# A change to a kernel

A Trainium2 kernel in raw Bass. Each change is traced through the code before it is run; then its result is given, and at the end why.

## The inputs

From the reference program:

~~~python
D_MODEL = 1024
BATCH = 1
SEQ = 2048
DEPTH = 1
DEC_BATCH = 1
DEC_SEQ = 64
PAST_LEN = 128
CHUNK = 64
ATTN_HEADS = 4
ATTN_HEAD_DIM = D_MODEL // 16
D_ATTN_QK = ATTN_HEADS * 2 * ATTN_HEAD_DIM
D_ATTN = ATTN_HEADS * 2 * ATTN_HEAD_DIM
REC_HEADS = 4
REC_KEY_DIM = D_MODEL // 8
REC_VAL_DIM = D_MODEL // 8
D_REC_K = REC_HEADS * REC_KEY_DIM
D_REC = REC_HEADS * REC_VAL_DIM
D_MIX = D_ATTN + D_REC
SPLIT_SIZES = (D_ATTN_QK, D_ATTN_QK, D_ATTN, D_ATTN, D_REC_K, D_REC_K, D_REC, D_REC)
PROJ_WIDTH = 2 * D_ATTN_QK + 2 * D_ATTN + 2 * D_REC_K + 2 * D_REC
Q_BLOCK = 128
EPS = 1e-6
ATTN_SCALE = ATTN_HEAD_DIM ** -0.5
kernel_name = 'hybrid_diffattn_hgrn2_streaming'
_drawn_inputs = setup_inputs
def setup_inputs(seed: int = 0) -> dict:
    key = jax.random.key(seed)
    ks = jax.random.split(key, 13)
    nrm = jax.random.normal
    f32 = jnp.float32
    return {
        'x_prompt': nrm(ks[0], (BATCH, SEQ, D_MODEL), f32),
        'x_sample': nrm(ks[1], (DEC_BATCH, DEC_SEQ, D_MODEL), f32),
        'cache_k': nrm(ks[2], (DEPTH, DEC_BATCH, PAST_LEN, ATTN_HEADS, 2 * ATTN_HEAD_DIM), f32),
        'cache_v': nrm(ks[3], (DEPTH, DEC_BATCH, PAST_LEN, ATTN_HEADS, 2 * ATTN_HEAD_DIM), f32),
        'state_h': 0.5 * nrm(ks[4], (DEPTH, DEC_BATCH, REC_HEADS, REC_KEY_DIM, REC_VAL_DIM), f32),
        'norm_g': 1.0 + 0.02 * nrm(ks[5], (DEPTH, D_MODEL), f32),
        'w_in': nrm(ks[6], (DEPTH, D_MODEL, PROJ_WIDTH), f32) * D_MODEL ** -0.5,
        'lambda_qk': 0.1 * nrm(ks[7], (DEPTH, 4, ATTN_HEAD_DIM), f32),
        'subln_g': 1.0 + 0.02 * nrm(ks[8], (DEPTH, 2 * ATTN_HEAD_DIM), f32),
        'rec_lb': 0.1 * nrm(ks[9], (DEPTH + 1, D_REC_K), f32),
        'rec_norm_g': 1.0 + 0.02 * nrm(ks[10], (DEPTH, REC_VAL_DIM), f32),
        'w_out': nrm(ks[11], (DEPTH, D_MIX, D_MODEL), f32) * D_MIX ** -0.5,
        'final_g': 1.0 + 0.02 * nrm(ks[12], (D_MODEL,), f32),
    }
def setup_inputs(seed=0):
    import zlib
    import numpy as np
    out = dict(_drawn_inputs(seed))
    spreads = {}
    factors = {}
    for name, (base, spread) in spreads.items():
        noise = np.random.default_rng([zlib.crc32(name.encode()), seed]).standard_normal(out[name].shape)
        drawn = base * np.exp(spread * noise) if base else spread * noise
        out[name] = jnp.asarray(drawn.astype(out[name].dtype))
    for name, factor in factors.items():
        out[name] = (out[name] * factor).astype(out[name].dtype)
    return out
~~~

## The kernel

This version passes the check below. Parts that the changes do not touch are left out, as marked.

~~~python
from contextlib import ExitStack
import numpy as np
import concourse.bass as bass
from concourse import mybir
P = 128
D_MODEL = 1024
SEQ = 2048
DEC = 64
PAST = 128
HEADS = 4
HD = 64
VD = 128
CHUNK = 64
KT = D_MODEL // P
PT = SEQ // P
NT = PT + 1
SAMPLE = NT - 1
# ... lines 18 to 33 left out
    return CACHE_SLOT * P, PAST + DEC
def chunks_of(t):
    k0, n = keys_of(t)
    return [(k0 + c, min(512, n - c), c) for c in range(0, n, 512)]
def blocks_of(t, c):
    k0, w, _ = chunks_of(t)[c]
# ... lines 40 to 50 stand in the diff
T_USES = NCH + 2 * NT + 1
# ... lines 52 to 58 stand in the diff
          rec_norm_g, w_out, final_g, y_prompt, y_sample, new_k_prompt, new_v_prompt, new_h_prompt,
          new_k_sample, new_v_sample, new_h_sample):
    f32, f32r, i32 = mybir.dt.float32, mybir.dt.float32r, mybir.dt.int32
    ALU, ACT, AX = mybir.AluOpType, mybir.ActivationFunctionType, mybir.AxisListType
    ctx = ExitStack()
    with ctx:
        def sb(name, shape, dt=f32):
            return ctx.enter_context(nc.sbuf_tensor(name, shape, dt))
        def ps(name):
            return ctx.enter_context(nc.psum_tensor(name, [P, 2, 512], f32))
        xs = nc.dram_tensor("xs", [NT, P, 2 * KT * P], f32).ap()
# ... lines 70 to 76 stand in the diff
        scores = sb("scores", [P, 2, SEQ])
        bias = sb("bias", [P, SEQ])
        at = sb("at", [P, 2, 512])
        qn = sb("qn", [P, 4, P])
        q2 = sb("q2", [P, 2, 2, P], f32r)
        kn = sb("kn", [P, 2, P])
# ... lines 83 to 98 left out
        causal = sb("causal", [P, NS - 1, P])
        st = sb("st", [P, P])
        kd = sb("kd", [P, P])
        state = sb("state", [P, P])
        state_s = sb("state_s", [P, P])
        mx = sb("mx", [P, 2, 2, P])
# ... lines 105 to 119 stand in the diff
        xn = vv[:, 0:2 * KT, :].rearrange("p (a k) c -> p a (k c)", a=2)
        kc = sb("kc", [P, 2, P])
        ident = sb("ident", [P, P])
        ones = sb("ones", [P, P])
        gains2 = sb("gains2", [P, 2, P])
        tables = (at[:, :, :].rearrange("p a c -> p (a c)").bitcast(i32), scores[:, 1, 1024:2048].bitcast(i32))
# ... lines 126 to 136 left out
        gn = sb("gn", [P, KT])
# ... lines 138 to 153 left out
        oar = ps("oar")
        PER = dict(
            w_hi_ready=2 * KT, w_freed=2 * (KT - 1), proj_b=NT, proj_done=NT, a_evac=NT, b_evac=NT, qk_nat=NT, qk_hi=NT + 1,
            pb_free=NT, z_ready=NT, gates=NT, rect_t=NT, qk_t=NT + 1,
            t_evac=T_USES, qk_done=2 * NCH, kscore_done=NT, qk_free=QK_USES, neg_max=NT, prob_ready=NT,
            combined=NCH, at_t=NCH, pv_done=NT, cum_ready=NT, dist_ready=NT, decay_ready=NT, k_decayed=NT,
# ... lines 160 to 166 stand in the diff
        PRIMED_BY = dict(gpsimd=("gates", "k_out0", "k_out1", "v_out", "mix_out0", "mix_out1", "h_out",
                                 "y_out0", "y_out1"),
                         vector=("a_evac", "pb_free", "fin_done", "qk_free", "fo_add"),
# ... lines 170 to 176 stand in the diff
            "masks_ready", "table_ready", "lam_dots", "lb_shifted", "setup_exp", "vec_setup", "pool_setup",
            "apart", "f0_t", "f0_hi", "f0_lo", "fo_t", "fo_hi", "fo_lo", "fo_mm", "fo_add", "fo_sq", "fo_rs", "fo_y"]}
        def need(eng, h, name, n):
            eng.wait_ge(S[name], h * PER[name] + (PRIME.get(name, 0) + n))
        def apart(eng):
            eng.sem_inc(S["apart"], 1)
# ... lines 183 to 217 left out
        def _(sp):
            def raw_load(weights, b, kt):
                place = raw_piece(weights, b, kt)
                if weights is None:
                    sp.dma_start(place, w_out[0, kt * P:(kt + 1) * P, 512 * b:512 * b + 512]
                                 ).then_inc(S[f"raw_in{b}{kt}"], 16)
                else:
                    rows = w_in[0, kt * P:(kt + 1) * P, :].rearrange("p (g h c) -> p g h c", g=8, h=HEADS)
                    sp.dma_start(place.rearrange("p (g c) -> p g c", g=4),
                                 rows[:, 4 * b:4 * b + 4, bass.ds(weights, 1), :].rearrange("p g o c -> p g (o c)")
                                 ).then_inc(S[f"raw_in{b}{kt}"], 16)
            def turned_load(t):
                if t > 1:
                    sp.wait_ge(S["x_lo"], t - 1)
                sp.dma_start(x_raw[t % 2], x_turned[t]).then_inc(S[f"xt_in{t % 2}"], 16)
            def rows_load(t):
# ... lines 234 to 236 left out
                if t < PT:
                    sp.dma_start(x_rows[t % 2], rows_of[t]).then_inc(name, 16)
                else:
                    sp.dma_start(x_rows[0][0:DEC, :], x_sample[0]).then_inc(name, 16)
# ... lines 241 to 248 left out
            sp.dma_start(gn[:, :], norm_turned[:, :]).then_inc(S["gains_in"], 16)
            turned_load(0)
            for kt in range(KT):
                raw_load(0, 1, kt)
            rows_load(0)
            for kt in range(KT):
                raw_load(0, 0, kt)
            turned_load(1)
            rows_load(1)
            with nc.allow_non_contiguous_dma(reason="small constants"):
                sp.dma_start(lamv[:, :, :].rearrange("p a d -> p (a d)"),
                             lambda_qk.rearrange("l a d -> l (a d)").to_broadcast([P, 4 * HD])
                             ).then_inc(S["const_in"], 16)
                sp.dma_start(gains2[:, 0, :], subln_g[0:1, :].to_broadcast([P, VD])).then_inc(S["const_in"], 16)
                sp.dma_start(gains2[:, 1, :], rec_norm_g[0:1, :].to_broadcast([P, VD])).then_inc(S["const_in"], 16)
                for r in range(2):
                    sp.dma_start(lbr[:, r, :], rec_lb[r].rearrange("(h d) -> d h", h=HEADS)
                                 ).then_inc(S["const_in"], 16)
            def mix_store(h, t):
                need(sp, h, "fin_done", t + 1)
                apart(sp)
                sp.dma_start(mix[t, :, :, bass.ds(h, 1), :].rearrange("p b o c -> p b (o c)"),
                             mx[:, t % 2, :, :]).then_inc(S[f"mix_out{t % 2}"], 16)
                if t == PT - 1:
                    sp.dma_start(new_h_prompt[0, 0, bass.ds(h, 1)].rearrange("o d v -> (o d) v"), state[:, :]
                                 ).then_inc(S["h_out"], 16)
            def sample_store(h):
                mix_store(h, SAMPLE)
                sp.dma_start(new_h_sample[0, 0, bass.ds(h, 1)].rearrange("o d v -> (o d) v"), state_s[:, :]
                             ).then_inc(S["hs_out"], 16)
            def load_heads(i, par):
                if not (isinstance(i, int) and i == 0):
                    sp.wait_ge(S["fo_t"], 2 * i + (par - 1))
                    apart(sp)
                sp.dma_start(heads_in[:, par, :],
                             mix[bass.ds(2 * i + par, 1)].rearrange("o p b h c -> (o p) (b h c)")
                             ).then_inc(S[f"mixin{par}"], 16)
            def head(h, last):
                def one_head(ap):
# ... lines 288 to 304 stand in the diff
                        sp.wait_ge(S[f"xs_out{t}"], 16 * XR_PER[t])
                    need(sp, h, "proj_done", done)
                    apart(sp)
                    x_load(t)
                for t in range(NT):
                    if first:
# ... lines 311 to 317 left out
                    elif 1 <= t and t + 2 < NT:
                        need(sp, h, "proj_done", t)
                        apart(sp)
                        x_load(t + 2)
                    if t == 3:
                        if first:
                            need(sp, h, "proj_done", 1)
                        else:
                            need(sp, h - 1, "pv_done", NT)
                            apart(sp)
                            sp.wait_ge(S["hs_out"], 16 * h)
                            apart(sp)
                            need(sp, h - 1, "qk_t", NT + 1)
                        for d in range(2):
                            sp.dma_start(kc[:, :, HD * d:HD * d + HD],
                                         one_head(cache_k[0, 0]).rearrange("t (m e) -> t m e", m=2)
                                         ).then_inc(S["cache_in"], 16)
# ... lines 335 to 346 stand in the diff
                        need(sp, h, "proj_done", SAMPLE)
                        need(sp, h, "mix_out0", 16 * (EVEN - 1))
# ... lines 349 to 357 stand in the diff
                    r0, n = (t * P, P) if t < PT else (0, DEC)
                    sp.dma_start(one_head(ko[0, 0, r0:r0 + n]), kn[0:n, t % 2, :]).then_inc(S[f"k_out{t % 2}"], 16)
                    sp.dma_start(one_head(vo[0, 0, r0:r0 + n]), vv[0:n, slot_of(t), :]).then_inc(S["v_out"], 16)
# ... lines 361 to 368 stand in the diff
                        sample_store(h - 1)
            head(0, False)
            for h in range(1, HEADS - 1):
                head(h, False)
            head(HEADS - 1, True)
# ... lines 374 to 376 left out
            def epi_store(i, par):
                sp.wait_ge(S["fo_y"], 2 * i + (par + 1))
                apart(sp)
# ... lines 380 to 386 left out
            sp.dma_start(gains[:, :], final_g.rearrange("(o d) -> o d", o=1).to_broadcast([P, D_MODEL])
                         ).then_inc(S["gains_in"], 16)
# ... lines 389 to 407 left out
            apart(sp)
            past(sp, "y_out1", 16 * ODD)
            apart(sp)
            need(sp, HEADS - 1, "k_out0", 16 * EVEN)
            apart(sp)
            need(sp, HEADS - 1, "k_out1", 16 * ODD)
            apart(sp)
            need(sp, HEADS - 1, "v_out", 16 * NT)
            apart(sp)
            need(sp, HEADS - 1, "h_out", 16)
            apart(sp)
            sp.wait_ge(S["hs_out"], 16 * HEADS)
            apart(sp)
        @block.tensor
        def _(pe):
# ... lines 423 to 425 left out
            def project(h, t, first):
                before = (h, t - 1) if t > 0 else None if first else (h - 1, SAMPLE)
                units = qk_units(before[1]) if before else []
                after = 2 if t > 0 else 4
                slot = t % XRING
                if first:
# ... lines 432 to 435 left out
                steps = [(b, kt) for b in (1, 0) for kt in range(KT)]
                for b, kt in steps:
                    if kt == 0:
                        need(pe, h, ("a_evac", "pb_free")[b], t)
                    if b == 0 and kt == 6:
                        transpose_recurrence(h, t, first)
                    if b == 0 and kt == 4 and t == SAMPLE and h == HEADS - 1:
                        first_transposes(0)
# ... lines 444 to 452 stand in the diff
                            last = mm(pab[:, b, :], x, w[:, kt, 512 * b:512 * b + 512],
                                      start=(kt == 0 and part == 0 and w is w_hi),
                                      stop=(kt == KT - 1 and part == 1))
                    if t == SAMPLE and kt < KT - 1:
                        last.then_inc(S["w_freed"], 1)
                    if b == 1 and kt >= 1:
                        for c, m in units[max(kt - after, 0):max(kt - after + 1, 0)]:
                            qk(*before, c, m)
                    if b == 0 and kt == 0:
                        for c, m in units[KT - after:]:
                            qk(*before, c, m)
                    if kt == KT - 1:
                        last.then_inc(S[("proj_done", "proj_b")[b]], 1)
            def rec_scores(h, t):
# ... lines 467 to 477 left out
                apart(pe)
                tr(oar[0:n, 1, 256:384], kl[:, 0, 0:n], ident[:, :]).then_inc(S["kd_t"], 1)
            def rec_output(h, t):
# ... lines 481 to 483 left out
                if t == SAMPLE:
                    need(pe, h, "cache_in", 64)
# ... lines 486 to 491 left out
            def attend(h, t, first, following):
                if t == SAMPLE:
                    need(pe, h, "cache_in", 64)
# ... lines 495 to 498 left out
                def transposes(c):
                    u = at_use(h, t, c)
                    need(pe, h, "t_evac", u - 1)
                    apart(pe)
                    need(pe, h, "combined", at_index[t, c] + 1)
                    apart(pe)
# ... lines 505 to 517 left out
                for c in range(len(chunks)):
# ... lines 519 to 522 left out
                    if c == len(chunks) - 1 and following:
                        transpose_qk(*following)
# ... lines 525 to 528 left out
            def transpose_recurrence(h, t, first):
# ... lines 530 to 535 left out
            def transpose_qk(h, t):
# ... lines 537 to 542 left out
                if t == SAMPLE:
                    u = t_use["cache", t]
                    need(pe, h, "t_evac", u - 1)
                    need(pe, h, "cache_in", 64)
# ... lines 547 to 561 left out
            def head(h, first):
                for t in range(NT):
                    project(h, t, first)
                    before = (h, t - 1) if t > 0 else None if first else (h - 1, SAMPLE)
                    if before:
                        attend(*before, first, (h, t))
# ... lines 568 to 578 left out
                last.then_inc(S[("f0_t", "fo_t")[part]], 1)
            def first_project():
                pe.wait_ge(S["fo_lo"], 1)
                need(pe, HEADS - 1, "a_evac", NT)
                for b, kt in [(b, kt) for b in (1, 0) for kt in range(KT)]:
                    if b == 0 and kt == 2:
# ... lines 585 to 593 stand in the diff
                                      start=(kt == 0 and part == 0 and w is w_hi),
                                      stop=(kt == KT - 1 and part == 1))
                    if b == 1 and kt in (4, 5):
                        qk(HEADS - 1, SAMPLE, 0, kt - 4)
                last.then_inc(S["fo_mm"], 1)
            def epi_transposes(i, par):
# ... lines 600 to 602 left out
                for kt in range(KT):
# ... lines 604 to 606 left out
            def epi_project(i, par):
# ... lines 608 to 610 left out
                for kt in range(KT):
                    for part in range(2):
                        x = xr[:, par, part, kt, :]
                        for w in ((w_hi, w_lo) if part == 0 else (w_hi,)):
                            for b in range(2):
                                last = mm(bank[:, b, :], x, w[:, kt, 512 * b:512 * b + 512],
                                          start=(kt == 0 and part == 0 and w is w_hi),
                                          stop=(kt == KT - 1 and part == 1))
# ... lines 619 to 636 left out
        def _(act):
# ... lines 638 to 640 left out
            def x_square(t):
                act.wait_ge(S[f"x_in{t % 2}"], 16 * (t // 2) + 16)
                F(x_rows[t % 2], x_rows[t % 2], ACT.Square, accum_out=xsq[:, t:t + 1]).then_inc(S["x_sq"], 1)
            def x_high(t):
# ... lines 645 to 647 left out
                F(xr[:, t % XRING, 0].rearrange("p k c -> p (k c)"), x_raw[t % 2], ACT.Copy).then_inc(S["x_hi"], 1)
            def split_weights(h, b, pieces):
                first = isinstance(h, int) and h < 0
                for kt in pieces:
                    if not first:
                        if kt < KT - 1:
# ... lines 654 to 661 stand in the diff
            act.wait_ge(S["gains_in"], 16)
            split_weights(-1, 1, range(KT))
            x_square(0)
            split_weights(-1, 0, range(KT))
            x_high(1)
            x_square(1)
# ... lines 668 to 753 left out
                if t > 0 or not (isinstance(h, int) and h == 0):
                    need(act, h, "k_decayed", t)
                    need(act, h, "q_decayed", t)
                F(xx[:, :, :], dd[:, :, :], ACT.Exp).then_inc(S["decay_ready"], 1)
            def head(h, first):
# ... lines 759 to 787 stand in the diff
                        copy_weights(*before, range(2, chunks))
# ... lines 789 to 798 stand in the diff
                act.wait_ge(S[("f0_t", "fo_t")[part]], 1)
                F(xr[:, 0, 0, 4 * part:4 * part + 4, :].rearrange("p k c -> p (k c)"), pab[:, 1, :], ACT.Copy
                  ).then_inc(S[("f0_hi", "fo_hi")[part]], 1)
            def epi_hi(i, par):
                act.wait_ge(S["fo_t"], 2 * i + (par + 1))
# ... lines 804 to 809 left out
            assert len(chunks_of(SAMPLE - 1)) == 4 and KT == 8
# ... lines 811 to 828 left out
        def _(dve):
# ... lines 830 to 832 left out
            setup = [0]
            def setup_link(ins):
                setup[0] += 1
                ins.then_inc(S["vec_setup"], 1)
                dve.wait_ge(S["vec_setup"], setup[0])
            def x_low(t):
                dve.wait_ge(S["x_hi"], t + 1)
                tt(xr[:, t % XRING, 1].rearrange("p k c -> p (k c)"), x_raw[t % 2],
                   xr[:, t % XRING, 0].rearrange("p k c -> p (k c)").bitcast(f32), ALU.subtract
                   ).then_inc(S["x_lo"], 1)
            def split_weights(h, b, pieces):
                for kt in pieces:
# ... lines 845 to 851 stand in the diff
                    low.then_inc(S["w_lo_vec"], 1)
# ... lines 853 to 860 stand in the diff
                v.tensor_tensor_reduce(out=nb[:, HD * j:HD * j + HD], in0=lamv[:, 2 * j, :], in1=lamv[:, 2 * j + 1, :], scale=1.0,
                                       scalar=0.0, op0=ALU.mult, op1=ALU.add, accum_out=lam[:, j:j + 1]
                                       ).then_inc(S["lam_dots"], 1)
            setup_link(tt(lb[:, :], lbr[:, 0, :], lbr[:, 1, :], ALU.max))
            for r in range(2):
                tt(lbw[:, r, :], lbr[:, r, :], lb[:, :], ALU.subtract).then_inc(S["lb_shifted"], 1)
            dve.wait_ge(S["setup_exp"], 2)
            setup_link(tt(lam[:, 4:5], lam[:, 3:4], lam[:, 2:3], ALU.subtract))
            setup_link(v.tensor_scalar_add(lam[:, 5:6], lam[:, 4:5], -LAM_INIT))
            setup_link(tt(lb[:, :], lbw[:, 2, :], lbw[:, 3, :], ALU.add))
            setup_link(v.reciprocal(oml[:, :], lb[:, :]))
            setup_link(tt(lb[:, :], lbw[:, 2, :], oml[:, :], ALU.mult))
            setup_link(tt(oml[:, :], lbw[:, 3, :], oml[:, :], ALU.mult))
            setup_link(ts(gains2[:, 0, :], gains2[:, 0, :], 1.0 - LAM_INIT, None, ALU.mult))
            chain = [0]
            def link(h, ins):
                chain[0] += 1
# ... lines 878 to 884 stand in the diff
                setup_link(last)
                setup_link(stt(bias[:, :], bias[:, :], -1.0, bias[:, :], ALU.mult, ALU.min))
                setup_link(v.memset(bias[0:CHUNK, SEQ - CHUNK:SEQ], MASKED))
            def head_start(h):
                if not (isinstance(h, int) and h == 0):
                    ts(bias[:, :], bias[:, :], 0.25, None, ALU.mult)
                v.tensor_copy(lbh[:, 0:1], lb[:, bass.ds(h, 1)])
                v.tensor_copy(lbh[:, 1:2], oml[:, bass.ds(h, 1)]).then_inc(S["head_set"], 1)
            def sum_scores(h, t):
                need(dve, h, "kscore_done", t + 1)
                for part, (a, b) in enumerate(((0, 4), (4, NS - 1))):
                    u = qk_use["rec", t, part]
                    tt(masked[:, a:b, :], qkb[:, u % 2, 0:P * (b - a)].rearrange("p (l c) -> p l c", c=P),
                       causal[:, a:b, :], ALU.mult).then_inc(S["qk_free"], 1)
# ... lines 899 to 914 left out
            def recurrence_columns(h, t):
# ... lines 916 to 919 left out
                stt(nb[:, :], pab[:, 1, 0:P], xrs[:, t:t + 1], rc[:, 0, :], ALU.mult, ALU.mult).then_inc(S["pb_free"], 1)
            def finish(h, t):
# ... lines 922 to 925 left out
                stt(mx[:, t % 2, 0, :], oar[:, 0, 0:P], rsa[:, 0:1], gate[:, a, 0, :], ALU.mult, ALU.mult)
                s = state if t < PT else state_s
                if t == 0:
                    need(dve, h, "h_out", 0)
                    v.tensor_copy(s[:, :], oar[:, 1, P:2 * P])
                else:
                    stt(s[:, :], s[:, :], total[:, a:a + 1], oar[:, 1, P:2 * P], ALU.mult, ALU.add)
                stt(mx[:, t % 2, 1, :], oar[:, 1, 0:P], rs[:, 1:2], gate[:, a, 1, :], ALU.mult, ALU.mult
                    ).then_inc(S["fin_done"], 1)
            def accumulate_decay(h, t):
                need(dve, h, "t_evac", rec_use(h, t) + 1)
                v.tensor_tensor_scan(dd[:, NX - 1, :], ones[:, :], lf[:, :], 0.0, ALU.mult, ALU.add
# ... lines 938 to 943 stand in the diff
                        u = qk_use["qk", t, c, m]
                        need(dve, h, "qk_done", qk_index[t, c, m] + 1)
                        if c > 0:
                            need(dve, h, "qk_free", u - 1)
                        apart(dve)
# ... lines 949 to 953 left out
                    if c == 0 and len(chunks) > 1:
                        finish(*before)
                    if c == 1:
                        apply_decay(h, t)
                need(dve, h, "qk_free", u + 1)
                ts(nmx[:, :], mxs[:, :, len(chunks) - 1], -SCALE, None, ALU.mult).then_inc(S["neg_max"], 1)
# ... lines 960 to 966 stand in the diff
                link(body, stt(cneg[:, :], sums[:, 0:1], rsum[:, 1:2], lam[:, 5:6], ALU.mult, ALU.mult))
                for _, w, off in chunks_of(t):
                    stt(scores[:, 0, off:off + w], scores[:, 1, off:off + w], cneg[:, 0:1], scores[:, 0, off:off + w],
                        ALU.mult, ALU.add).then_inc(S["combined"], 1)
            def apply_decay(h, t):
                at_last = P - 1 if t < PT else DEC - 1
                need(dve, h, "decay_ready", t + 1)
                v.tensor_copy(total[:, slot3(t):slot3(t) + 1], xx[:, NX - 1, at_last:at_last + 1])
                tt(kl[:, :, :], kt_[:, :].unsqueeze(1).to_broadcast([P, NS, P]), xx[:, 0:NS, :], ALU.mult
                   ).then_inc(S["k_decayed"], 1)
            def head(h, first):
                chain[0] = 0 if first else -2
                head_start(h)
                for t in range(NT):
                    before = (h, t - 1) if t > 0 else None if first else (h - 1, SAMPLE)
                    recurrence_columns(h, t)
                    if before:
                        sum_scores(*before)
                        combine(*before, h)
# ... lines 986 to 1007 stand in the diff
                dve.wait_ge(S[("f0_hi", "fo_hi")[part]], 1)
                blocks = slice(4 * part, 4 * part + 4)
                tt(xr[:, 0, 1, blocks, :].rearrange("p k c -> p (k c)"), pab[:, 1, :],
                   xr[:, 0, 0, blocks, :].rearrange("p k c -> p (k c)").bitcast(f32), ALU.subtract
                   ).then_inc(S[("f0_lo", "fo_lo")[part]], 1)
# ... lines 1013 to 1017 left out
            def epi_add(i, par):
                dve.wait_ge(S[f"rowsin{par}"], 16 * i + 16)
                apart(dve)
# ... lines 1021 to 1024 left out
            def epi_normalise(i, par):
                dve.wait_ge(S["fo_rs"], 2 * i + (par + 1))
                past(dve, f"y_out{par}", 16 * i)
                stt(xn[:, par, :], rows_in[:, par, :], trs[:, par:par + 1], gains[:, :],
                    ALU.mult, ALU.mult).then_inc(S["fo_y"], 1)
# ... lines 1030 to 1038 left out
            dve.wait_ge(S["gains_in"], 32)
# ... lines 1040 to 1054 left out
        def _(pool):
            g = nc.gpsimd
            prime(pool, "gpsimd")
            setup = [0]
            def setup_link(ins):
                setup[0] += 1
                ins.then_inc(S["pool_setup"], 1)
                pool.wait_ge(S["pool_setup"], setup[0])
            g.memset(half[:, :], -0.5)
            g.memset(ident[:, :], 0.0)
            setup_link(g.memset(causal[:, :, :], 1.0))
            g.affine_select(out=ident[:, :], in_=ident[:, :], compare_op=ALU.not_equal, fill=1.0, base=0,
                            pattern=[[-1, P]], channel_multiplier=1).then_inc(S["masks_ready"], 1)
            def x_scale(t):
                pool.wait_ge(S["x_sq"], t + 1)
                setup_link(g.tensor_scalar(xms[:, t:t + 1], xsq[:, t:t + 1], 1.0 / D_MODEL, EPS, ALU.mult, ALU.add))
                setup_link(g.tensor_tensor(xrs[:, t:t + 1], xms[:, t:t + 1], half[:, 0:1], ALU.pow))
                g.tensor_scalar(nrs[:, t:t + 1], xrs[:, t:t + 1], -1.0, None, ALU.mult).then_inc(S["x_rs"], 1)
            def row_scale(ready, signal, n, par):
                pool.wait_ge(S[ready], n)
                apart(pool)
                g.tensor_scalar(tms[:, par:par + 1], tsq[:, par:par + 1], 1.0 / D_MODEL, EPS, ALU.mult, ALU.add
                                ).then_inc(S[signal + "_mean"], 1)
                pool.wait_ge(S[signal + "_mean"], n)
                g.tensor_tensor(trs[:, par:par + 1], tms[:, par:par + 1], half[:, 0:1], ALU.pow
                                ).then_inc(S[signal], 1)
            def split_weights(h, b, pieces):
                for kt in pieces:
# ... lines 1083 to 1097 stand in the diff
                       channel_multiplier=2).then_inc(S["table_ready"], 1)
            def keep(out, pattern, base, step):
                return g.affine_select(out=out, in_=out, compare_op=ALU.is_ge, fill=0.0, base=base,
                                       pattern=pattern, channel_multiplier=step)
            for j, size in enumerate((BASE,) + tuple(2 * s for s in HALVES)):
                nblk = P // size
                out = causal[:, j, :].rearrange("p (b r) -> p b r", b=nblk)
                setup_link(keep(out, [[-size, nblk], [0, size]], 0, 1))
                if j == 0:
                    setup_link(keep(out, [[size, nblk], [1, size]], 0, -1))
                else:
                    setup_link(keep(out, [[size, nblk], [0, size]], size // 2 - 1, -1))
                    setup_link(keep(out, [[0, nblk], [1, size]], -(size // 2), 0))
# ... lines 1111 to 1115 left out
            def gates(h, t):
                need(pool, h, "z_ready", t + 1)
                link(h, g.tensor_tensor(zz[:, :, :], zz[:, :, :], ez[:, :, :], ALU.mult))
                g.tensor_tensor(gate[:, slot3(t), :, :], zz[:, :, :], gains2[:, :, :], ALU.mult).then_inc(S["gates"], 1)
            def apply_decay(h, t):
                need(pool, h, "decay_ready", t + 1)
                g.tensor_tensor(ql[:, :, :], qt[:, :].unsqueeze(1).to_broadcast([P, NS, P]), xx[:, NX - NS:NX, :],
                                ALU.mult).then_inc(S["q_decayed"], 1)
            def head_scales(h, t, body):
                need(pool, h, "sumsq", t + 1)
                apart(pool)
                link(body, g.tensor_scalar(ms[:, :], ssq[:, :], 1.0 / VD, EPS, ALU.mult, ALU.add))
                link(body, g.tensor_tensor(rs[:, :], ms[:, :], half[:, :], ALU.pow))
                g.tensor_tensor(rsa[:, :], rs[:, 0:1], rsum[:, 0:1], ALU.mult).then_inc(S["rs_ready"], 1)
# ... lines 1130 to 1144 left out
                g.tensor_tensor(dd[:, 0, 0:n], cum[:, n - 1:n].to_broadcast([P, n]), cum[:, 0:n], sub
                                ).then_inc(S["dist_ready"], 1)
            def head(h, first):
                chain[0] = 0 if first else -2
                for t in range(NT):
                    before = (h, t - 1) if t > 0 else None if first else (h - 1, SAMPLE)
# ... lines 1151 to 1166 stand in the diff
            head_scales(HEADS - 1, SAMPLE, HEADS - 1)
            assert chain[0] == PER["pool_chain"]
            with pool.Fori(0, PAIRS) as i:
                for par in range(2):
                    row_scale("fo_sq", "fo_rs", 2 * i + (par + 1), par)
            row_scale("fo_sq", "fo_rs", NT, 0)
_INS = ["x_turned", "norm_turned", "x_prompt", "x_sample", "cache_k", "cache_v", "state_h", "w_in", "lambda_qk", "subln_g", "rec_lb",
        "rec_norm_g", "w_out", "final_g"]
_OUTS = [(1, SEQ, D_MODEL), (1, DEC, D_MODEL), (1, 1, SEQ, HEADS, 2 * HD), (1, 1, SEQ, HEADS, VD),
         (1, 1, HEADS, VD, VD), (1, 1, DEC, HEADS, 2 * HD), (1, 1, DEC, HEADS, VD), (1, 1, HEADS, VD, VD)]
# ... lines 1177 to 1183 stand in the diff
    turned[PT, :, :, :DEC] = np.asarray(inputs["x_sample"])[0].reshape(DEC, KT, P).transpose(2, 1, 0)
    laid = dict(inputs, x_turned=turned.reshape(NT, P, KT * P),
                norm_turned=np.asarray(inputs["norm_g"])[0].reshape(KT, P).T)
    for name in _INS:
        a = np.ascontiguousarray(laid[name])
        arrays[f"in_{name}"] = a
# ... lines 1190 to 1195 left out
~~~

## The check

Each version is built for the chip and then run in the instruction-level simulator with its race detector on. The run must end, and the outputs must be finite and agree with the reference within bounds. A version can fail by a data race, a semaphore race, a deadlock, NaN or inf, wrong values, a read of memory that it has not written, or a refusal by the build. The simulator fills memory that was never written with NaN and refuses most reads of bytes that still belong to an earlier tile.

## Change 1, to the kernel above

~~~diff
--- before.py
+++ after.py
@@ -40,11 +40,18 @@
     return [(b, (k0 + b) // P, min(P, w - b)) for b in range(0, w, P)]
 def slot3(t):
     return 2 if t == SAMPLE else t % 2
-def lo_of(b, kt):
-    before = 0 if b else 1
+def lo_of(h, b, kt):
+    if h > 0:
+        name = "w_lo_pool" if b else "w_lo_vec"
+        return name, LO_FIRST[name] + (h - 1) * KT + kt + 1
+    ahead = 0 if b else 1
     if kt in LO_POOL:
-        return "w_lo_pool", before * len(LO_POOL) + LO_POOL.index(kt) + 1
-    return "w_lo_vec", before * (KT - len(LO_POOL)) + kt + 1 - sum(j < kt for j in LO_POOL)
+        return "w_lo_pool", ahead * len(LO_POOL) + LO_POOL.index(kt) + 1
+    return "w_lo_vec", ahead * (KT - len(LO_POOL)) + kt + 1 - sum(j < kt for j in LO_POOL)
+def scaled_of(h, b, kt):
+    if h == 1:
+        return (0 if b else KT) + kt + 1
+    return 2 * KT * (h - 1) + 2 * kt + (1 if b else 2)
 def hi_of(b, kt):
     return (0 if b else KT) + kt + 1
 NCH = sum(len(chunks_of(t)) for t in range(NT))
@@ -52,7 +59,7 @@
 QK_USES = 2 * NCH + 2 * NT
 XRING = 3
 LO_POOL = (2, 6)
-LO_PER = dict(w_lo_vec=2 * (KT - len(LO_POOL)), w_lo_pool=2 * len(LO_POOL))
+LO_FIRST = dict(w_lo_vec=2 * (KT - len(LO_POOL)), w_lo_pool=2 * len(LO_POOL))
 EVEN, ODD = (NT + 1) // 2, NT // 2
 PAIRS = PT // 2
 def build(nc, x_turned, norm_turned, x_prompt, x_sample, cache_k, cache_v, state_h, w_in, lambda_qk, subln_g, rec_lb,
@@ -70,7 +77,7 @@
         mix = nc.dram_tensor("mix", [NT, P, 2, HEADS, VD], f32).ap()
         w_hi = sb("w_hi", [P, KT, 1024], f32r)
         w_lo = sb("w_lo", [P, KT, 1024], f32r)
-        w_raw = sb("w_raw", [P, 4, 1024])
+        w_raw = sb("w_raw", [P, 8, 1024])
         xr = sb("xr", [P, XRING, 2, KT, P], f32r)
         kp = sb("kp", [P, 2, SLOTS * P], f32r)
         vv = sb("vv", [P, SLOTS, VD])
@@ -105,15 +112,15 @@
         junk = sb("junk", [P, 2 * P])
         junk_rows = (bias[:, D_MODEL:2 * D_MODEL],
                      dd[:, 0:8, :].rearrange("p a c -> p (a c)"))
-        x_raw = (w_raw[:, 0, :], w_raw[:, 1, :])
-        x_rows = (w_raw[:, 2, :], w_raw[:, 3, :])
+        x_raw = (w_raw[:, 4, :], w_raw[:, 5, :])
+        x_rows = (w_raw[:, 6, :], w_raw[:, 7, :])
         w_raw0 = ([scores[:, m, 1024 * a:1024 * a + 1024] for m in range(2) for a in range(2)]
                   + [vv[:, 8 * a:8 * a + 8, :].rearrange("p k c -> p (k c)") for a in range(2)]
                   + [bias[:, 1024 * a:1024 * a + 1024] for a in range(2)])
         w_halves = w_raw[:, :, :].rearrange("p s (a c) -> p (s a) c", a=2)
         def raw_piece(weights, b, kt):
             first = isinstance(weights, int) and weights == 0
-            return w_raw0[kt][:, 512 * b:512 * b + 512] if first else w_halves[:, kt, :]
+            return w_raw0[kt][:, 512 * b:512 * b + 512] if first else w_halves[:, KT * (1 - b) + kt, :]
         gains = bias[:, 0:D_MODEL]
         heads_in = xr[:, 2].rearrange("p a k c -> p a (k c)").bitcast(f32)
         rows_in = scores[:, :, SEQ - D_MODEL:SEQ]
@@ -160,7 +167,7 @@
             q_decayed=NT, kd_t=NT, kd_evac=NT, rec_acc=NT, rec_out=NT, sumsq=NT, rs_ready=NT, fin_done=NT,
             head_set=1, vec_chain=2 * NT, pool_chain=3 * NT, act_chain=3 * NT,
             k_out0=16 * EVEN, k_out1=16 * ODD, v_out=16 * NT, mix_out0=16 * EVEN, mix_out1=16 * ODD,
-            h_out=16, hs_out=16, cache_in=64, w_scaled=2 * len(LO_POOL), **LO_PER)
+            h_out=16, hs_out=16, cache_in=64)
         PRIME = dict(a_evac=1, pb_free=1, fin_done=1, qk_free=2, t_evac=2, gates=1,
                      k_out0=16, k_out1=16, v_out=16, mix_out0=16, mix_out1=16, h_out=16,
                      fo_mm=2, fo_add=2, y_out0=16, y_out1=16)
@@ -170,7 +177,7 @@
                          scalar=("t_evac",), tensor=("fo_mm",))
         assert sorted(PRIME) == sorted(sum(PRIMED_BY.values(), ()))
         S = {name: ctx.enter_context(nc.semaphore(name)) for name in list(PER) + [
-            "x_in0", "x_in1", "gains_in", "const_in", *(f"raw_in{b}{kt}" for b in range(2) for kt in range(KT)), "xs_out0",
+            "w_lo_vec", "w_lo_pool", "w_scaled", "x_in0", "x_in1", "gains_in", "const_in", *(f"raw_in{b}{kt}" for b in range(2) for kt in range(KT)), "xs_out0",
             "xs_out1", "xs_out2", "xr_in0", "xr_in1", "xr_in2", "y_out0", "y_out1", "mixin0", "mixin1",
             "rowsin0", "rowsin1",
             "xt_in0", "xt_in1", "x_sq", "x_rs", "x_hi", "x_lo", "fo_rs_mean",
@@ -288,17 +295,12 @@
                     return ap[:, bass.ds(h, 1), :].rearrange("t o d -> t (o d)")
                 first = isinstance(h, int) and h == 0
                 following = None if last else h + 1
-                def raw_ahead(kt):
+                def raw_ahead(b, kt):
                     if not first:
-                        name, n = lo_of(0, kt)
-                        need(sp, h, name, n)
+                        name, n = lo_of(h, b, kt)
+                        sp.wait_ge(S[name], n)
                         apart(sp)
-                    raw_load(following, 1, kt)
-                def raw_behind(kt):
-                    name, n = lo_of(1, kt)
-                    need(sp, h + 1, name, n)
-                    apart(sp)
-                    raw_load(following, 0, kt)
+                    raw_load(following, b, kt)
                 def ahead_load(h, done, t):
                     assert (done - 1) % XRING == t
                     if first:
@@ -335,12 +337,15 @@
                         sp.dma_start(vv[:, CACHE_SLOT, :], one_head(cache_v[0, 0])).then_inc(S["cache_in"], 16)
                         sp.dma_start(state_s[:, :], state_h[0, 0, bass.ds(h, 1)].rearrange("o d v -> (o d) v")
                                      ).then_inc(S["cache_in"], 16)
-                    if t == (SAMPLE - 1 if first else 2):
+                    if t == 2:
+                        for kt in range(KT):
+                            raw_ahead(1, kt)
+                    if t == (SAMPLE - 1 if first else 5):
                         if first:
                             sp.wait_ge(S["x_lo"], NT)
                             sp.wait_ge(S["x_sq"], NT)
                         for kt in range(KT):
-                            raw_ahead(kt)
+                            raw_ahead(0, kt)
                     if not last and t >= NT - 2:
                         ahead_load(h, t, 2 if t == NT - 2 else 0)
                     if t == SAMPLE and last:
@@ -349,9 +354,6 @@
                         load_heads(0, 0)
                         need(sp, h, "mix_out1", 16 * (ODD - 1))
                         load_heads(0, 1)
-                    if t == SAMPLE:
-                        for kt in range(2):
-                            raw_behind(kt)
                     need(sp, h, "a_evac", t + 1)
                     apart(sp)
                     ko, vo = (new_k_prompt, new_v_prompt) if t < PT else (new_k_sample, new_v_sample)
@@ -361,8 +363,6 @@
                     if t == SAMPLE:
                         if not last:
                             ahead_load(h, NT, 1)
-                        for kt in range(2, KT):
-                            raw_behind(kt)
                     if t > 0:
                         mix_store(h, t - 1)
                     elif not first:
@@ -444,9 +444,9 @@
                     if b == 0 and kt == 2 and before:
                         rec_scores(*before)
                     if t == 0:
-                        name, n = lo_of(b, kt)
+                        name, n = lo_of(h, b, kt)
                         need(pe, h, "w_hi_ready", hi_of(b, kt))
-                        need(pe, h, name, n)
+                        pe.wait_ge(S[name], n)
                     for part in range(2):
                         x = xr[:, slot, part, kt, :]
                         for w in ((w_hi, w_lo) if part == 0 else (w_hi,)):
@@ -585,9 +585,9 @@
                         epi_transposes(0, 1)
                     if b == 0 and kt == 5:
                         rec_scores(HEADS - 1, SAMPLE)
-                    name, n = lo_of(b, kt)
+                    name, n = lo_of(HEADS, b, kt)
                     need(pe, HEADS, "w_hi_ready", hi_of(b, kt))
-                    need(pe, HEADS, name, n)
+                    pe.wait_ge(S[name], n)
                     for part in range(2):
                         for w in ((w_hi, w_lo) if part == 0 else (w_hi,)):
                             last = mm(pab[:, b, :], xr[:, 0, part, kt, :], w[:, kt, 512 * b:512 * b + 512],
@@ -654,8 +654,11 @@
                             need(act, h, "w_freed", (0 if b else KT - 1) + kt + 1)
                         else:
                             need(act, h, ("proj_done", "proj_b")[b], NT)
-                    act.wait_ge(S[f"raw_in{b}{kt}"], (h + 1) * 16 + 16)
-                    gain = gn[:, kt:kt + 1] if h + 1 < HEADS else 1.0
+                    if 0 < h + 1 < HEADS:
+                        act.wait_ge(S["w_scaled"], scaled_of(h + 1, b, kt))
+                    else:
+                        act.wait_ge(S[f"raw_in{b}{kt}"], (h + 1) * 16 + 16)
+                    gain = gn[:, kt:kt + 1] if first else 1.0
                     F(w_hi[:, kt, 512 * b:512 * b + 512], raw_piece(h + 1, b, kt), ACT.Copy, scale=gain
                       ).then_inc(S["w_hi_ready"], 1)
             x_high(0)
@@ -759,29 +762,31 @@
                 chain[0] = 0
                 for t in range(NT):
                     before = (h, t - 1) if t > 0 else None if first else (h - 1, SAMPLE)
+                    if t == SAMPLE:
+                        split_weights(h, 1, range(6))
                     recurrence_columns(h, t)
+                    if t == SAMPLE:
+                        split_weights(h, 1, (6, 7))
                     if before:
                         softmax_exp(*before)
                     if first and t + 2 < NT:
                         x_square(t + 2)
                     if t == SAMPLE and h == HEADS - 1:
                         first_hi(0)
-                    if t == SAMPLE:
-                        split_weights(h, 1, (0, 1))
                     if before:
                         copy_decayed_keys(*before)
                     if t == 0:
                         need(act, h, "head_set", 1)
                     copy_recurrence(h, t)
                     if t == SAMPLE:
-                        split_weights(h, 1, (2, 3))
+                        split_weights(h, 0, (0, 1))
                     chunks = len(chunks_of(before[1])) if before else 0
                     attention_columns(h, t, lambda c: copy_weights(*before, (c,)) if c < chunks else None)
                     if t == SAMPLE:
                         for c in range(4):
                             if c >= 2:
                                 copy_weights(h, t - 1, (c,))
-                            split_weights(h, 1, (4 + c,))
+                            split_weights(h, 0, (2 + c,))
                         if h == HEADS - 1:
                             first_hi(1)
                     elif before:
@@ -789,10 +794,10 @@
                     copy_qk(h, t)
                     if before:
                         sum_squares(*before)
+                    if t == SAMPLE:
+                        split_weights(h, 0, (6, 7))
                     decay_exp(h, t)
                     gate_sigmoids(h, t)
-                    if t == SAMPLE:
-                        split_weights(h, 0, range(KT))
                     if first and t + 2 < NT:
                         x_high(t + 2)
             def first_hi(part):
@@ -845,7 +850,7 @@
                     need(dve, h + 1, "w_hi_ready", hi_of(b, kt))
                     half_ = slice(512 * b, 512 * b + 512)
                     out, raw, high = w_lo[:, kt, half_], raw_piece(h + 1, b, kt), w_hi[:, kt, half_].bitcast(f32)
-                    if h + 1 < HEADS:
+                    if h + 1 == 0:
                         low = stt(out, raw, gn[:, kt:kt + 1], high, ALU.mult, ALU.subtract)
                     else:
                         low = tt(out, raw, high, ALU.subtract)
@@ -853,8 +858,8 @@
             v.memset(ones[:, :], 1.0)
             dve.wait_ge(S["gains_in"], 16)
             x_low(0)
-            split_weights(-1, 1, (0, 1, 3, 4, 5, 7))
-            split_weights(-1, 0, (0, 1, 3, 4, 5, 7))
+            split_weights(-1, 1, (0, 1, 3, 5, 7))
+            split_weights(-1, 0, (0, 1, 3, 5, 7))
             x_low(1)
             dve.wait_ge(S["const_in"], 80)
             for j in range(2):
@@ -878,7 +883,7 @@
                 ins.then_inc(S["vec_chain"], 1)
                 need(dve, h, "vec_chain", chain[0])
             def make_bias():
-                dve.wait_ge(S["w_lo_pool"], LO_PER["w_lo_pool"])
+                dve.wait_ge(S["w_lo_pool"], LO_FIRST["w_lo_pool"])
                 for part in range(2):
                     dve.wait_ge(S["table_ready"], part + 1)
                     last = v.tensor_copy(bias[:, 1024 * part:1024 * part + 1024], tables[part])
@@ -938,6 +943,8 @@
                                      ).then_inc(S["cum_ready"], 1)
             def biased_scores(h, t, before):
                 chunks = chunks_of(t)
+                if t == SAMPLE:
+                    apply_decay(h, t)
                 zero = SEQ - P - P * (t if t < PT else 1)
                 for c, (_, w, off) in enumerate(chunks):
                     for m in range(2):
@@ -960,7 +967,8 @@
                 if len(chunks) == 1:
                     if before:
                         finish(*before)
-                    apply_decay(h, t)
+                    if t < SAMPLE:
+                        apply_decay(h, t)
             def combine(h, t, body):
                 need(dve, h, "prob_ready", t + 1)
                 link(body, v.reciprocal(rsum[:, :], sums[:, :]))
@@ -986,22 +994,18 @@
                     if t == SAMPLE and h == HEADS - 1:
                         first_lo(0)
                     if t == SAMPLE:
-                        split_weights(h, 1, (0, 1))
+                        split_weights(h, 0, (0, 1))
                     accumulate_decay(h, t)
                     if t == SAMPLE:
-                        split_weights(h, 1, (3,))
+                        split_weights(h, 0, (2, 3, 4))
                     if first and t == 0:
                         make_bias()
-                    if t == SAMPLE:
-                        split_weights(h, 1, (4, 5, 7))
                     if t == SAMPLE and h == HEADS - 1:
                         first_lo(1)
                     split_qk(h, t)
                     if t == SAMPLE:
-                        split_weights(h, 0, (0, 1, 3))
+                        split_weights(h, 0, (5, 6, 7))
                     biased_scores(h, t, before)
-                    if t == SAMPLE:
-                        split_weights(h, 0, (4, 5, 7))
                     if first and t + 2 < NT:
                         x_low(t + 2)
             def first_lo(part):
@@ -1083,15 +1087,20 @@
                     need(pool, h + 1, "w_hi_ready", hi_of(b, kt))
                     half_ = slice(512 * b, 512 * b + 512)
                     out, raw, high = w_lo[:, kt, half_], raw_piece(h + 1, b, kt), w_hi[:, kt, half_].bitcast(f32)
-                    if h + 1 < HEADS:
-                        g.tensor_scalar(raw, raw, gn[:, kt:kt + 1], None, ALU.mult).then_inc(S["w_scaled"], 1)
-                        need(pool, h + 1, "w_scaled", lo_of(b, kt)[1])
+                    if h + 1 == 0:
+                        g.tensor_scalar(raw, raw, gn[:, kt:kt + 1], None, ALU.mult).then_inc(S["pool_setup"], 1)
+                        setup[0] += 1
+                        pool.wait_ge(S["pool_setup"], setup[0])
                     g.tensor_tensor(out, raw, high, ALU.subtract).then_inc(S["w_lo_pool"], 1)
+            def scale_weights(h, b, kt):
+                pool.wait_ge(S[f"raw_in{b}{kt}"], (h + 1) * 16 + 16)
+                raw = raw_piece(h + 1, b, kt)
+                g.tensor_scalar(raw, raw, gn[:, kt:kt + 1], None, ALU.mult).then_inc(S["w_scaled"], 1)
             split_weights(-1, 1, LO_POOL)
             x_scale(0)
             split_weights(-1, 0, LO_POOL)
             x_scale(1)
-            name, n = lo_of(0, 3)
+            name, n = lo_of(0, 0, 3)
             pool.wait_ge(S[name], n)
             for part in range(2):
                 g.iota(tables[part], pattern=[[-2, 1024]], base=2 * (SEQ - P - 1024 * part),
@@ -1151,16 +1160,19 @@
                     if first and t + 2 < NT:
                         x_scale(t + 2)
                     if t == SAMPLE:
-                        split_weights(h, 1, (2,))
+                        if first:
+                            for kt in range(KT):
+                                scale_weights(h, 0, kt)
+                        split_weights(h, 1, range(KT))
                     exponents(h, t)
-                    if t == SAMPLE:
-                        split_weights(h, 1, (6,))
                     if before:
                         head_scales(*before, h)
                     apply_decay(h, t)
                     gates(h, t)
-                    if t == SAMPLE:
-                        split_weights(h, 0, LO_POOL)
+                    if 7 <= t < 7 + KT and h + 1 < HEADS:
+                        scale_weights(h, 1, t - 7)
+                        if not first:
+                            scale_weights(h, 0, t - 7)
             head(0, True)
             for h in range(1, HEADS):
                 head(h, False)
@@ -1177,7 +1189,7 @@
 def kernel(**inputs):
     import concourse.bacc as bacc
     from concourse.bass_utils import run_bass_kernel_spmd
-    nc = bacc.Bacc("TRN2", target_bir_lowering=False, num_devices=1)
+    nc = bacc.Bacc("TRN2", target_bir_lowering=False, num_devices=1, dynamic_dma_scratch_size=1024)
     arrays, args = {}, []
     turned = np.zeros((NT, P, KT, P), np.float32)
     turned[:PT] = np.asarray(inputs["x_prompt"])[0].reshape(PT, P, KT, P).transpose(0, 3, 2, 1)
~~~

### Trace

1. The hunks, in order.
- `lo_of` takes `h`; for `h > 0`, b=1 counts on `w_lo_pool` and b=0 on `w_lo_vec`. `scaled_of` is new.
- `LO_PER` becomes `LO_FIRST`; `LO_POOL = (2, 6)` is an unchanged context line.
- `w_raw` grows from [P, 4, 1024] to [P, 8, 1024]. `x_raw` and `x_rows` move to rows 4 to 7. `raw_piece` uses `w_halves` slot `KT * (1 - b) + kt`.
- `w_scaled`, `w_lo_vec` and `w_lo_pool` leave `PER` and become plain semaphores.
- SP: `raw_ahead(b, kt)` runs at t=2 for b=1, and at t=15 (first head) or t=5 for b=0. `raw_behind` is removed.
- PE: both weight waits become `pe.wait_ge(S[name], n)`.
- ACT: for heads 1 to 3 it waits on `w_scaled`; the gain is 1.0 after the first weights. The split calls move.
- DVE: the first gain form is kept for `h + 1 == 0`. The initial splits become `(0, 1, 3, 5, 7)`. Later heads split b=0 only. `apply_decay` moves for SAMPLE.
- Pool: `scale_weights` is new; b=1 splits are whole; the initial scale links through `pool_setup`.
- The DMA scratch size becomes 1024.

2. Space. `w_raw` adds 4 * 1024 * 4 = 16384 bytes per partition. The Trainium skill's SBUF page gives 16 KiB per partition to descriptor scratch, and the diff asks for less scratch. The other tensors are partly left out, so the total cannot be formed.

3. Aliasing of the raw pieces. For b=1, slots 0..7 of 512 columns cover `w_raw` rows 0..3. For b=0, slots 8..15 cover rows 4..7, the same as `x_raw` and `x_rows`. Does the first head's early load at t=2 hit x data? It writes b=1 slots only, in rows 0..3, and weights 0 live in `w_raw0`, so no bytes are shared. The b=0 load at t=15 stands behind `sp.wait_ge(S["x_lo"], NT)` and `sp.wait_ge(S["x_sq"], NT)`, which cover the x readers. Both close.

4. Is the second `raw_in1kt` increment ordered with the first wait? At t=2 SP has passed `need(sp, h, "a_evac", t + 1)` for t=0 and 1. That evacuation follows the projection, which waited for `w_hi_ready`, which followed ACT's `raw_in` wait. Ordered.

5. Later reloads. For h=1, b=1, kt=0 SP waits `w_lo_pool` >= 4 + 0 + 0 + 1 = 5. Pool posts 4 initially, then one per piece after its subtraction, itself after `w_hi_ready`. So the raw piece's readers are finished.

6. `w_scaled` counts. Head 0: b=1 kt 0..7 at t=7..14 gives 1..8, then b=0 at SAMPLE gives 9..16. `scaled_of(1, 1, 0)` = 1 and `scaled_of(1, 0, 7)` = 16. Head 1 alternates b=1, b=0: `scaled_of(2, 1, 0)` = 16 + 1 and `scaled_of(2, 0, 7)` = 16 + 14 + 2 = 32. Head 2 continues to 48. Head 3 scales nothing, and ACT then waits on `raw_in` at 4 * 16 + 16 = 80. All agree.

7. Initial low parts: which engine makes each kt? DVE's calls are now `split_weights(-1, 1, (0, 1, 3, 5, 7))` and `split_weights(-1, 0, (0, 1, 3, 5, 7))`. Pool's are `split_weights(-1, 1, LO_POOL)` and the b=0 call, with `LO_POOL = (2, 6)`. The union is {0, 1, 2, 3, 5, 6, 7}: kt=4 belongs to neither. ACT's `split_weights(-1, 1, range(KT))` writes `w_hi` only. Is `w_lo[:, 4, :]` written otherwise? The printed writers of `w_lo` are the DVE and Pool splits; later calls come at SAMPLE for the next head, long after head 0's t=0 projection.

8. Does a constant make up for it? `LO_FIRST["w_lo_vec"]` = 2 * (8 - 2) = 12, while DVE posts 5 + 5 = 10. The first-head branch gives, for b=1: kt=0 → 1, kt=1 → 2, kt=3 → 3, kt=4 → 4, kt=5 → 5, kt=7 → 6. Increments arrive as kt 0→1, 1→2, 3→3, 5→4, 7→5, then b=0 kt 0→6.

9. PE in `project(0, 0, True)`, b=1. At kt=4, `lo_of(0, 1, 4)` = ("w_lo_vec", 0 + 4 + 1 - 1) = 4. The fourth increment belongs to piece 5, so the wait passes. For part 0 the loop over `(w_hi, w_lo)` then runs `mm(pab[:, 1, :], x, w_lo[:, 4, 512:1024])`. Those 2048 bytes per partition have no writer so far, so the matmul reads the simulator's NaN fill.

10. Does anything stop PE earlier? Its waits for kt=0..3 are vec 1, vec 2, pool 1 and vec 3, all met. `w_hi_ready` at 5 is supplied by ACT. The x operand comes from `x_high(0)` and `x_low(0)`, which precede the splits. DVE's five b=1 pieces depend on `w_hi_ready` from ACT and raw loads, not on PE. So kt=4 is reached on every schedule.

11. The same omission further on. For b=0 the values are 6 + (kt + 1 - pool pieces below): kt=4 gives 10, which is met; kt=5 gives 6 + 6 - 1 = 11, above the 10 that DVE ever posts before its next split at SAMPLE. DVE's head 0 work needs this projection, so PE waits for ever at b=0, kt=5. That hang lies behind the read of step 9 in PE's own order.

12. Other waits. Pool's `lo_of(0, 0, 3)` = 6 + 3 + 1 - 1 = 9 is met at 10. It is meant to cover b=0 kt=3 and, under the shifted count, 9 is posted by kt=5, so it is not short. Its `table_ready` writes touch `scores[:, 1, 1024:2048]`, raw piece 3, and `at`; piece 3 of b=0 posts at 8. No fault there. `make_bias` waits `w_lo_pool` 4, which is reached, but it overwrites `bias` (pieces 6 and 7) only after DVE's own splits.

13. `apply_decay` for SAMPLE moves ahead of the score loop: it waits `decay_ready`, posted by ACT's `decay_exp`, whose order against `qk_free` passes partly through left-out lines. Nothing is claimed from it.

14. Weighing. The head 1 to 3 hand-over counts agree as printed. The initial low part of kt=4 is left without an owner in both halves. The first consequence in PE's order, certain on every schedule, is a matmul on never-written `w_lo[:, 4, 512:1024]`. If the simulator lets the NaN through, PE then hangs at b=0, kt=5. The forecast is a failure by a read of unwritten memory, with NaN or the hang as the alternative label.

Verdict before the run: it reads memory that it has not written, or goes out of bounds (chance of passing: 3 in 100).

### Result

The version read memory that it had not written, or went out of bounds.

~~~text
RuntimeError: Attempt to read data for sbuf tensor w_lo (id: 7) accessed memory that's uninitialized
~~~

## Trying a fix

Steps 7 to 9 found it: the message's `w_lo` is the unwritten `w_lo[:, 4, :]` read by the matmul. `LO_POOL` must own piece 4, which both initial DVE tuples dropped; that one line also corrects `LO_FIRST` and every first-head count, closing step 11's hang.

~~~diff
--- before.py
+++ after.py
@@ -59,5 +59,5 @@
 QK_USES = 2 * NCH + 2 * NT
 XRING = 3
-LO_POOL = (2, 6)
+LO_POOL = (2, 4, 6)
 LO_FIRST = dict(w_lo_vec=2 * (KT - len(LO_POOL)), w_lo_pool=2 * len(LO_POOL))
 EVEN, ODD = (NT + 1) // 2, NT // 2
~~~

Pool now writes piece 4 in both halves. DVE posts 10 and Pool 6, equal to `LO_FIRST`; kt=4 waits for Pool 2 or 5, and kt=5 of b=0 for DVE 9. `lo_of(0, 0, 3)` becomes 8, exactly piece 3's post. No space is added. The remaining risk is a deadlock or race in the moved head 1 to 3 splits, which the early failure may have hidden; their printed counts agree. Chance of passing: 90 in 100.

The patched version passed the check.

The run confirms that an owner for piece 4 in both halves removes the failure; it was not run on a chip. The patch cures the fault and keeps the shortened DVE tuples. "`LO_POOL` must own piece 4" is too strong: putting `4` back into both DVE tuples would also supply the writer and the 12 posts of the old `LO_FIRST`, but would undo part of the change. No wait is added beyond piece 4's own.

## Why change 1 failed

The check forbids most reads of never-written bytes, this matmul's among them. A wait by count proves only that enough pieces were posted; which ones these are depends on the order in which the engine posts them. Before the change, the DVE tuples and `LO_POOL` together held all eight pieces, so each count matched its piece.

A chip would be harmed too, by the code: PE would multiply whatever those bytes held, then hang in b=0 at `kt == 5` (not run).

The trace in hindsight. The forecast was right. Step 7 decided it, and steps 8 and 9 hold: the wait by position was met by another piece. The hang of step 11 stands on the counts, but the read stopped the run first; the patched version, in which DVE posts 10 and the wait is for 9, does not have it. The result settles the doubt in step 14 whether the read itself stops the run: it does. Steps 2 and 13 rested on left-out lines and claimed nothing firm. Step 14 is false where it says that the head 1 to 3 hand-over counts agree as printed. For b=0 they start from `LO_FIRST["w_lo_vec"]` = 12, while DVE had posted only 10. In head 1 the wait for `kt == 6` is therefore for 19, but DVE stands at 18 until its next split at SAMPLE, which needs this projection: a second hang, behind that of step 11. The patch makes that wait 17, which is piece 6's own post. The passing run shows no fault in the new hand-over of steps 3 to 6, in the simulator only.

To carry over. When a fixed set of pieces is split between engines by literal lists, form the union of the lists and check it is complete. Then recount each counting semaphore, because a wait by position can be met by a different piece's increment.
